# A change to a kernel

A Trainium2 kernel in raw Bass. Each change is traced through the code before it is run; then its result is given, and at the end why.

## The inputs

From the reference program:

~~~python
D_MODEL = 1024
BATCH = 1
SEQ = 512
DEPTH = 2
GRID_W = 64
CTX_LEN = 256
N_EVEN = (DEPTH + 1) // 2
N_ODD = DEPTH // 2
EPS = 1e-6
ADA_CHUNKS = 6
H_A = 8
Q_LORA = 256
KV_LORA = 128
NOPE_DIM = 64
ROPE_DIM = 32
QK_DIM = NOPE_DIM + ROPE_DIM
V_DIM = 64
ROPE_BASE = 10000.0
Q_BLOCK = 128
H_R = 8
DK_R = 64
DV_R = 64
RET_CHUNK = 128
RET_W = H_R * DK_R
MLA_IN = Q_LORA + KV_LORA + ROPE_DIM
IN_WIDTH = MLA_IN + 4 * RET_W
MIX_W = H_A * V_DIM + H_R * DV_R
S5_GROUP = 16
S5_GROUPS = D_MODEL // S5_GROUP
S5_STATE = 64
S5_CHUNK = 128
DT_MIN = 1e-3
DT_MAX = 1e-1
D_FF = 4 * D_MODEL
DEPTH_2 = 1
CHUNK = 64
MEM_LEN = 256
CONV_W = 4
GDN_HEADS = 4
GDN_DK = 128
GDN_DV = 128
GDN_QK = GDN_HEADS * GDN_DK
GDN_VD = GDN_HEADS * GDN_DV
LRU_DIM = D_MODEL // 2
LRU_BLOCKS = 8
LRU_BW = LRU_DIM // LRU_BLOCKS
LRU_C = 8.0
MIX_DIM = GDN_VD + LRU_DIM
IN_SPLITS = (3 * GDN_QK, GDN_VD, GDN_HEADS, GDN_HEADS, LRU_DIM, LRU_DIM)
IN_COLS = 3 * GDN_QK + GDN_VD + 2 * GDN_HEADS + 2 * LRU_DIM
def setup_inputs(seed=0):
    out = dict(first_inputs(seed))
    for name, value in second_inputs(seed + 1).items():
        if name != "x":
            out[name + "_2"] = value
    return out
def setup_inputs(seed=0):
    import zlib
    import numpy as np
    out = dict(_drawn_inputs(seed))
    spreads = {}
    factors = {'norm1_g': 4.287,
     'norm2_g': 2.723,
     'mla_q_norm_g': 8.0,
     'mla_kv_norm_g': 8.0,
     'mla_qn_g': 8.0,
     'mla_kn_g': 8.0,
     's5_a_re_f': 64.0,
     's5_b_re_f': 9.093,
     's5_b_im_f': 9.342,
     's5_c_re_f': 10.834,
     's5_c_im_f': 3.247,
     's5_log_dt_f': 3.242,
     's5_a_re_b': 64.0,
     's5_a_im_b': 2.691,
     's5_b_re_b': 10.15,
     's5_b_im_b': 10.375,
     's5_c_re_b': 9.755,
     's5_c_im_b': 10.37,
     's5_log_dt_b': 3.333,
     'gdn_norm_w_2': 2.764,
     'lru_conv_b_2': 2.73,
     'lru_ba_2': 41.024,
     'lru_bx_2': 8.0,
     'norm_xattn_w_2': 6.143,
     'norm_mem_w_2': 4.678,
     'norm_ffn_w_2': 8.0}
    for name, (base, spread) in spreads.items():
        noise = np.random.default_rng([zlib.crc32(name.encode()), seed]).standard_normal(out[name].shape)
        drawn = base * np.exp(spread * noise) if base else spread * noise
        out[name] = __import__('jax').numpy.asarray(drawn.astype(out[name].dtype))
    for name, factor in factors.items():
        out[name] = (out[name] * factor).astype(out[name].dtype)
    return out
~~~

## The kernel

This version passes the check below. Parts that the changes do not touch are left out, as marked.

~~~python
from contextlib import ExitStack
import numpy as np
import concourse.bass as bass
from concourse import mybir
F32 = mybir.dt.float32
I32 = mybir.dt.int32
U32 = mybir.dt.uint32
ALU = mybir.AluOpType
ACT = mybir.ActivationFunctionType
AX_X = mybir.AxisListType.X
P = 128
D = 1024
KD = D // P
NL = 512
# ... lines 15 to 31 left out
PH, PNK, PTOPK = 8, 128, 16
NBANK = 8
ARENA = 22 * 1024
NSLOT = 4
ADA_IN_MLA = 6
SLOT = 4096
# ... lines 38 to 92 left out
def mla_order():
    yield from (("proj", 0), ("qsq", 0), ("kturn", 0), ("rot", 0), ("ada", 0), ("adarow", 0))
    for n in range(6 * H_A + 5):
# ... lines 96 to 99 left out
        for lag, step in ((2, "turn"), (3, "out")):
            if 0 <= n - lag < 6 * H_A:
                yield step, n - lag
# ... lines 103 to 112 left out
    for step, n in mla_order():
# ... lines 114 to 117 left out
        elif step in ("turn", "proj", "kturn", "mturn"):
# ... lines 119 to 148 left out
ERING = 8
AGROUP = 4
EXPERTS = PH * PTOPK
ROWS = NL // P * EXPERTS
V_LAG, ACT_LAG, DIAG_LAG, SUM_LAG, TILE_LAG = 12, 9, 10, 12, 14
ACT_GROUPS = 4
ADD_ROWS, ADD_LAG, ADD_FLUSH, ADD_FROM = 80, 13, 95, ROWS
SCORE_AHEAD, SCORE_LEAD, CHOICE_LEAD, EXP_LEAD, SHARE_LEAD = 34, 28, 25, 15, 10
CHOICE_STEPS, CHOICE_FIRST = 13, 3
SIDE_COST = {"glu": 68, "lsq": 4, "lsum": 34, "lscl": 4, "up": 34, "dn": 34, "msq": 4, "msum": 34, "mscl": 4, "lruz": 4, "ab": 20, "sp1": 10, "sp2": 10, "sp3": 15, "xr": 34, "gate": 34, "lg": 14,
             "le": 10, "ls": 15, "qkv": 34, "z": 34, "gq": 4, "gs": 6, "gr": 8, "gn": 12, "ktok": 12, "vtok": 12, "pa": 40, "pb": 40, "eye": 2,
             "ia": 30, "ib": 40, "uw": 30, "sa": 20, "sc": 20, "sv": 44, "os": 8, "or": 8, "on": 12, "w2": 34,
             "xsq": 4, "xsum": 34, "xscl": 4, "xq": 34, "xscore": 14, "xnorm": 2, "xturn": 12, "xout": 12, "wo": 34,
             "fsq": 4, "fsum": 34, "fscl": 4, "pq": 34}
# ... lines 163 to 195 stand in the diff
    if not 0 <= v < ROWS:
        return False
    return v % 4 >= 2 if v < ADD_ROWS else v >= ADD_FROM and v % 8 in (2, 3)
def rows_added(v):
    return sum(added(x) for x in range(v))
def rows_summed(v):
    return v - rows_added(v)
# ... lines 203 to 207 left out
def side_order(h):
# ... lines 209 to 216 left out
    yield from steps("lg", 2, 4) + [("qkv", 0), ("le", 0), ("le", 1), ("qkv", 1), ("le", 2), ("le", 3), ("qkv", 2), ("ls", 0), ("ls", 1)]
    yield from [("qkv", 3), ("ls", 2), ("ls", 3)] + steps("qkv", 4, 8) + steps("gq", 0, 4)
    yield from steps("qkv", 8, 10) + steps("z", 0, 2) * first + steps("gs", 0, 4) + steps("gr", 0, 4) + steps("qkv", 10, 11) + steps("gn", 0, 4)
    yield from steps("gq", 4, 8) + steps("qkv", 11, 12) + steps("z", 2, 3) * first + steps("gs", 4, 8) + steps("gr", 4, 8)
    yield from steps("gn", 4, 8) + steps("z", 0, 4) * (not first)
    yield from steps("vtok", 0, 2) + steps("ktok", 0, 2) + steps("z", 3, 4) * first + [("pa", 0), ("pb", 0), ("pa", 1), ("pb", 1)]
# ... lines 223 to 228 left out
    for n in range(4):
        yield "sa", n
# ... lines 231 to 233 left out
    yield from steps("os", 0, 3) + steps("or", 0, 1) + steps("os", 3, 4) + steps("or", 1, 4) + steps("on", 0, 4) + steps("w2", 0, 8)
    yield from steps("xsq", 0, 8) + steps("xsum", 0, 1) + steps("xscl", 0, 8) + steps("xq", 0, 8)
    for n in range(11):
        for lag, step in enumerate(("xscore", "xnorm", "xturn", "xout")):
            if 0 <= n - lag < 8:
                yield step, n - lag
    yield from steps("wo", 0, 8) + steps("fsq", 0, 8) + steps("fsum", 0, 1) + steps("fscl", 0, 8) + steps("pq", 0, 16)
GATE_AT = {
    "PE": {("gr", 7): (("gla", 0), ("glb", 0)), ("vtok", 1): (("gla", 1),), ("pb", 0): (("glb", 1),), ("pb", 1): (("gla", 2),), ("ib", 2): (("glb", 2),),
           ("ib", 4): (("gla", 3),), ("uw", 1): (("glb", 3),), ("sa", 0): (("gla", 4),), ("sa", 1): (("glb", 4),), ("sa", 2): (("gla", 5),),
           ("sa", 3): (("glb", 5),), ("sv", 1): (("gla", 6),), ("os", 3): (("glb", 6), ("gla", 7), ("glb", 7))},
    "ACT": {("gn", 7): (("glu", 0),), ("pb", 0): (("glu", 1),), ("ib", 2): (("glu", 2),), ("uw", 1): (("glu", 3),), ("sa", 1): (("glu", 4),),
            ("sa", 3): (("glu", 5),), ("on", 3): (("glu", 6), ("glu", 7)), ("gq", 3): (("z", 0), ("z", 1))},
    "DVE": {("gn", 7): (("glu", 0),), ("pa", 1): (("glu", 1),), ("ia", 3): (("glu", 2),), ("sa", 0): (("glu", 3),), ("sc", 1): (("glu", 4),),
            ("sc", 3): (("glu", 5),), ("on", 3): (("glu", 6), ("glu", 7))}}
GATE_ROTATES = (0, 4, 7)
def first_order(engine):
    moved = {s for ss in GATE_AT[engine].values() for s in ss if s[0] == "z"}
    for step, n in side_order(0):
        if (step, n) not in moved:
            yield 0, step, n
        for s, m in GATE_AT[engine].get((step, n), ()):
# ... lines 256 to 268 left out
def side_ticks():
    at_, spent, order = {}, 0, list(side_order(1))
    total = sum(SIDE_COST[s] for s, n in order if s != "pq")
    for step, n in order:
# ... lines 273 to 276 left out
        at_.setdefault(k, []).append((step, n))
        spent += SIDE_COST[step]
    return at_
# ... lines 280 to 303 stand in the diff
            return t
# ... lines 305 to 311 stand in the diff
    for n in range(CHOICE_STEPS):
        u = unit_at(k, CHOICE_LEAD - n)
        if u is not None:
# ... lines 315 to 321 left out
def tokens_at(k):
    return {2 * P - 16: 2, 3 * P - 16: 3}.get(k)
def side_tickets(h, banks):
    t, turn = [], 0
    for h, step, n in first_order("PE") if h == 0 else ((1, step, n) for step, n in side_order(1)):
        count = SIDE_BANKS.get(step, 0)
        if step == "gla" and n not in GATE_ROTATES:
            t.append((f"glu{h}_{n}", 1, (2,)))
        elif step == "gla":
            t.append((f"glu{h}_{n}", 1, (banks[turn % len(banks)],)))
            turn += 1
        elif h == 1 and (step, n) in LATE_TAIL:
            t.append((f"{step}{h}_{n}", count, (5,)))
        elif count:
            t.append((f"{step}{h}_{n}", count, tuple(banks[(turn + x) % len(banks)] for x in range(count))))
            turn += count
        if h == 0 and (step, n) in (("pq", 3), ("pq", 7)):
            t.append((f"psc{n // 4}", 1, (2,)))
        if h == 0 and (step, n) == ("pq", 7):
            t += [("htok0", 2, (0, 1)), ("htok1", 2, (0, 1))]
    return t
# ... lines 343 to 350 stand in the diff
        if tokens_at(k):
            t.append((f"htok{tokens_at(k)}", 2, TOKEN_BANKS[tokens_at(k)]))
        for step, n in SIDE.get(k, ()):
            if step in SIDE_BANKS:
                t.append(next(side))
    assert next(side, None) is None
# ... lines 357 to 387 left out
      for step, i in s5_order()],
# ... lines 389 to 398 left out
    step, b = LATE_BLOCKS[j]
    return f"{step}1_{2 * b + 1}", 0
PLAN_BLOCKS = [
# ... lines 402 to 421 left out
    ("pq0", 4, lambda j: (f"pq0_{4 * j + 3}", 0), (0, 1, 2, 3)),
# ... lines 423 to 429 left out
def build(nc, I, consts, out):
    ctx = ExitStack()
    with ctx:
# ... lines 433 to 435 left out
        def S(name):
            if name not in sems:
                sems[name] = ctx.enter_context(nc.semaphore(name))
            return sems[name]
# ... lines 440 to 446 left out
        ticket0, bank_of, use_of = {}, [], []
        _uses, _turn = [0] * NBANK, 0
        for _name, _count, *_own in PLAN_TICKETS:
            ticket0[_name] = len(bank_of)
            for _j in range(_count):
# ... lines 452 to 455 left out
                bank_of.append(_b)
                use_of.append(_uses[_b])
# ... lines 458 to 464 left out
        def filled(eng, t, extra=0):
            eng.wait_ge(S(f"bank{bank_of[t]}_full"), use_of[t] + 1 + extra)
            return ps[bank_of[t]]
# ... lines 468 to 475 left out
        def emptied(eng, t, extra=0):
            eng.wait_ge(S(f"bank{bank_of[t]}_free"), use_of[t] + 1 + extra)
        ring = sb("ring", [P, NSLOT, SLOT])
        block0, last_use, slot_of, load_of = {}, [], [], []
        ring_part = [ring[:, s, :] for s in range(NSLOT)] + [ring[:, 2, SLOT // 2:SLOT], ring[:, 3, SLOT // 2:SLOT]]
        _slot, _loads = 0, [0] * len(ring_part)
        for _name, _count, _uses, *_own in PLAN_BLOCKS:
            block0[_name] = len(last_use)
            for _j in range(_count):
                _t, _o = _uses(_j)
                last_use.append(ticket0[_t] + _o)
                _s = _own[0][_j % len(_own[0])] if _own else _slot
                _slot = (_s + 1) % NSLOT
                slot_of.append(_s)
                load_of.append(_loads[_s])
                _loads[_s] += 1
        def load_block(eng, b, src, extra=0):
            before = [c for c in range(b) if slot_of[c] == slot_of[b]] or [c for c in range(b) if (slot_of[b], slot_of[c]) in ((NSLOT, 2), (NSLOT + 1, 3))]
            if before:
                filled(eng, last_use[before[-1]], extra)
# ... lines 496 to 521 left out
        def at(off, n, parts=slice(0, P)):
            assert off + n <= ARENA, (off, n)
            return arena[parts, off:off + n]
# ... lines 525 to 531 left out
        x_in = at(0, 6 * D).rearrange("p (t d) -> p t d", t=6)
# ... lines 533 to 544 left out
        for _i, _vec in enumerate((VEC_A, VEC_B, VEC_C)):
            _n = sum(v.shape[0] for _, v in _vec)
            vec_rows.append((at(6 * D + _i * P, P), _vec, _n))
            vec_cols.append(sb(f"vec_cols{_i}", [P, _n]))
# ... lines 549 to 556 left out
        SMALL_LOADS = sum(len(v) for _, v, _ in vec_rows) + 2 - len(ACT_VECS)
# ... lines 558 to 739 left out
        def mlp_loads(sp, l):
            w1 = I["mlp_w1"][l].rearrange("(k p) n -> p k n", p=P)
            w2 = I["mlp_w2"][l].rearrange("(k p) n -> p k n", p=P)
            next1 = I["mlp_w1"][1].rearrange("(k p) n -> p k n", p=P)
            next2 = I["mlp_w2"][1].rearrange("(k p) n -> p k n", p=P)
            def keep(row, src):
                sp.dma_start(late_weights[bass.ds(row, 1)].rearrange("o p (k n) -> p (o k) n", k=KD), src).then_inc(S("weights_kept"), 16)
            def quarter(b0, q, extra):
                for j in range(2):
                    load_block(sp, b0 + j, w1[:, :, bass.ds(q * 1024 + j * 512, 512)], extra)
                    for b in (2 * j, 2 * j + 1):
                        if l == 0:
                            keep(q * 8 + b, next1[:, :, bass.ds(q * 1024 + b * 256, 256)])
# ... lines 753 to 756 left out
                for j in range(2):
                    load_block(sp, b0 + 2 + j, w2[:, bass.ds(q * 8, 8), j * 512:(j + 1) * 512], extra)
                    for b in (2 * j, 2 * j + 1):
                        if l == 0:
                            keep(q * 8 + 4 + b, next2[:, bass.ds(q * 8, 8), b * 256:b * 256 + 256])
# ... lines 762 to 769 left out
        def mlp_products(pe, l, tbs):
            nb = len(tbs)
            t0, uses, b0 = ticket0[f"mlp{l}"], 16 * nb // NBANK, block0[f"mlp{l}"]
            with pe.Fori(0, MLP_Q) as i:
                for part, x in enumerate((hT, hid)):
                    for j in range(2):
                        bi = b0 + 2 * part + j
                        pe.wait_ge(S(f"weights{slot_of[bi]}"), i * 16 + 16 * (load_of[bi] + 1))
                        w = ring[:, slot_of[bi], :].rearrange("p (k n) -> p k n", k=8)
# ... lines 779 to 867 left out
        def lead(ap, n):
            return ap.unsqueeze(2).to_broadcast([ap.shape[0], ap.shape[1], n, ap.shape[2]])
        def s5_input_side(eng, r0, d, c, tmp, step):
            ks = slice(1, 9) if d == 0 else slice(0, 8)
            p = [bcast(s5_pw[:, a, d, bass.ds(r0, 4), ks], 16) for a in range(2)]
            b = [lead(s5_b[:, d, a, bass.ds(r0, 4), :], 8) for a in range(2)]
# ... lines 874 to 880 left out
        def s5_output_side(eng, r0, d, c, tmp, step):
            p = [bcast(s5_pw[:, a, d, bass.ds(r0, 4), slice(d, 8 + d)], 16) for a in range(2)]
            w = [lead(s5_c[:, d, a, bass.ds(r0, 4), :], 8) for a in range(2)]
# ... lines 884 to 894 left out
        def reg(n, size=1024, off=0):
            base, m = (ring[:, 2 + n // 4], n % 4) if n < 8 else (arena[:, 4096:8192], n - 8)
# ... lines 897 to 908 left out
        qkvT = ring[:, 3, 0:3072].rearrange("p (m n) -> p m n", m=12)
# ... lines 910 to 936 left out
        mem_in = ring[:, 1, 2 * D:4 * D].rearrange("p (t d) -> p t d", t=2)
        memT, mem_h = (ring[:, 2, 2048 * n:2048 * n + 2048].rearrange("p (k n) -> p k n", k=KD) for n in range(2))
        kv_made, kv_read, kv_kept = ring[:, 1], at(14336, 4096), nc.dram_tensor("kv_kept", (P, 4096), F32).ap()
# ... lines 940 to 943 left out
        xkT = [x[:, 0:2048].rearrange("p (k n) -> p k n", k=KD) for x in (kv_read, ring[:, 3], kv_made)]
        xv_tok = [x[:, 2048:4096].rearrange("p (t d) -> p t d", t=2) for x in (kv_read, ring[:, 3], kv_made)]
# ... lines 946 to 957 left out
        rstd_mem = ring[:, 1, 0:MEM]
        TBM = ((0, MEM),)
        XDH = D // XA_H
        xat_scale = XDH ** -0.5
        NVEC = 2 * PH
        expert_rows = nc.dram_tensor("expert_rows", (PNK * PNK, 2 * D), F32).ap()
        F_KEPT = 16 * 64
        def keep_rows(sp, a, which):
            for w in which:
                sp.dma_start(expert_rows[bass.ds(a, 512), w * D:(w + 1) * D], (I["peer_u_2"], I["peer_v_2"])[w][0][bass.ds(a, 512), :])\
# ... lines 968 to 970 left out
        h_tok = [ctx_part(xT, 0), ctx_part(xT, 4)] + [psum[:, b[0]:b[1] + 1, :] for b in TOKEN_BANKS.values()]
        onehot = [ctx_part(hT, 4 * b).rearrange("p (s h) (k j) -> p s h k j", s=2, k=PTOPK) for b in range(2)]
# ... lines 973 to 979 stand in the diff
        gate = at(19968, 512).rearrange("p (t e) -> p t e", t=NTL)
        psc = heads(at(20480, 512))
# ... lines 982 to 991 left out
        gate_sum = rstd[:, 96:98]
        dots = rstd[:, NL:NL + AGROUP * DOT_GROUPS]
# ... lines 994 to 1006 stand in the diff
        TICKS = range(ROWS + TILE_LAG + 5)
        block_ = ctx.enter_context(nc.Block())
        @block_.sync
        def _(sp):
# ... lines 1011 to 1027 left out
            for b in range(8):
                sp.dma_start(gate_weights[b % 4].rearrange("p (k n) -> p k n", k=KD)[:, :, bass.ds(b // 4 * 256, 256)],
# ... lines 1030 to 1042 left out
            for i in range(S5_TILES):
# ... lines 1044 to 1051 left out
                for j in {1: (0, 1), 3: (2,), 5: (3,)}.get(i, ()):
# ... lines 1053 to 1056 left out
            sp.dma_start(kv_kept, kv_made).then_inc(S("kv_moved"), 16)
            sp.wait_ge(S("kv_moved"), 16)
            ada_load(sp, block0["ada1_4"], 1, 4)
            for j in range(4):
                load_block(sp, block0["glu"] + j, I["s5_w_glu"][0].rearrange("(k p) n -> p k n", p=P)[
                    :, :, D * (j % 2) + 512 * (j // 2):D * (j % 2) + 512 * (j // 2) + 512])
# ... lines 1063 to 1103 left out
            sp.dma_start(kv_read, kv_kept).then_inc(S("kv_moved"), 16)
# ... lines 1105 to 1131 left out
            sp.dma_start(ring[:, 3, :], kv_kept).then_inc(S("kv_moved"), 16)
# ... lines 1133 to 1143 left out
        def _(pool):
# ... lines 1145 to 1226 left out
            pool.dma_start(gpar[:, 0, :], I["gdn_a_log_2"][0].partition_broadcast(P)).then_inc(S("mix2_landed"), 16)
            pool.dma_start(gpar[:, 1, :], I["gdn_dt_bias_2"][0].partition_broadcast(P)).then_inc(S("mix2_landed"), 16)
            add_squares(pool, "l1b", "l1b_sq", glu_sq, 0, HALF)
# ... lines 1230 to 1287 stand in the diff
                r = 0
                for name, v in vec:
                    if name in ACT_VECS:
# ... lines 1291 to 1315 left out
            for name, m in MLA_IN_ORDER:
# ... lines 1317 to 1321 left out
                for b, (lo, hi) in enumerate(TBS):
                    t = ticket0[name] + b
                    bank = filled(act, t)
                    if m == 3:
                        act.activation(kr_sq[NOPE:QK, lo:hi], bank[NOPE:QK, 0:hi - lo], ACT.Square)
                        drained(act.activation(krT[NOPE:QK, lo:hi], bank[NOPE:QK, 0:hi - lo], ACT.Copy, scale=small[NOPE:QK, 3:4]), t)
                        continue
# ... lines 1329 to 1342 left out
            for step, n in mla_order():
                if step == "qsq":
# ... lines 1345 to 1351 left out
                    continue
                if step == "adarow":
# ... lines 1354 to 1356 left out
                    continue
# ... lines 1358 to 1364 left out
                elif step == "scores" or step == "turn" and n >= 6 * H_A - 2:
                    if step == "scores" and n >= 2:
                        turn_kept(act, n - 2)
                    if step == "turn":
                        turn_kept(act, n)
                        continue
# ... lines 1371 to 1460 left out
            def memory(step, n):
                t = ticket0.get(f"{step}0_{n}")
# ... lines 1463 to 1471 left out
                elif step == "memsum":
                    bank = filled(act, t)
                    drained(act.activation(rstd_mem, bank[:, 0:MEM], ACT.Sqrt, bias=eps_col, scale=1.0 / D), t)
# ... lines 1475 to 1489 left out
            for step, i in s5_order():
                if (step, i) in MEMORY:
                    memory(step, i)
                    continue
# ... lines 1494 to 1520 left out
            for half in HALVES:
                for k in range(KD):
                    act.activation(hT[:, k, half], hT[:, k, half], ACT.Gelu_apprx_tanh).then_inc(S("gelu"), 1)
# ... lines 1524 to 1537 left out
            def side(step, h, n):
                o, x, t = HALVES[h], HT * h + n, ticket0.get(f"{step}{h}_{n}")
# ... lines 1540 to 1571 left out
                elif step == "gate":
                    bank = filled(act, t)
                    drained(act.activation(gateT[:, n, :], bank[:, 0:HALF], ACT.Gelu_apprx_tanh), t)
# ... lines 1575 to 1592 left out
                elif step == "qkv":
# ... lines 1594 to 1606 left out
                elif step == "gn":
# ... lines 1608 to 1644 left out
                elif step == "on":
                    emptied(act, ticket0[f"os{h}_{n}"])
                    rsqrt_guess(act, o_rt[:, n, :], o_y2[:, n, :], "o_guess")
                elif step == "xsq":
                    emptied(act, ticket0[f"w2{h}_{n}"])
# ... lines 1650 to 1653 left out
                elif step in ("lsum", "msum", "xsum", "fsum"):
                    bank = filled(act, t)
                    drained(act.activation(rstd[:, o], bank[:, 0:HALF], ACT.Sqrt, bias=eps_col, scale=1.0 / D), t)
# ... lines 1657 to 1660 left out
                elif step == "xscore":
                    t = ticket0[f"xscore{h}_{n}"]
# ... lines 1663 to 1686 left out
            def final_swap(T_):
                act.wait_ge(S("v_used"), rows_summed(EXPERTS * (T_ + 1)))
# ... lines 1689 to 1702 left out
            def final_root(T_):
                act.wait_ge(S("fin_dve"), 4 * T_ + 2)
                act.activation(fin[:, 3:4], fin[:, 2:3], ACT.Sqrt, bias=eps_col, scale=1.0 / D).then_inc(S("fin_act"), 1)
# ... lines 1706 to 1708 left out
            for h, step, n in first_order("ACT"):
                if (step, n) not in LATE_QUERIES:
                    side(step, h, n)
# ... lines 1712 to 1719 left out
            for k in TICKS:
                if tile_end(k, "swap") is not None:
                    final_swap(tile_end(k, "swap"))
                    final_squares(tile_end(k, "swap"))
                if tile_end(k, "rows") is not None:
# ... lines 1725 to 1737 stand in the diff
                if unit_at(k, SCORE_LEAD):
                    keep_scores(unit_at(k, SCORE_LEAD))
                    if unit_at(k, SCORE_LEAD) == 4:
# ... lines 1741 to 1743 left out
                for step, n in LATE_QUERIES[2 * k:2 * k + 2]:
                    side(step, 0, n)
                if unit_at(k, EXP_LEAD):
                    gate_exp(unit_at(k, EXP_LEAD))
                for step, n in SIDE.get(k, ()):
                    side(step, 1, n)
        @block_.vector
        def _(dve):
# ... lines 1752 to 1804 left out
            for step, n in mla_order():
                if step in ("adarow", "turn", "ada", "proj", "kturn", "mturn"):
                    continue
                if step == "qsq":
# ... lines 1809 to 1815 left out
                    continue
# ... lines 1817 to 2115 left out
            def side(step, h, n):
# ... lines 2117 to 2195 left out
                elif step == "gn":
# ... lines 2197 to 2199 left out
                elif step == "vtok":
# ... lines 2201 to 2265 left out
                elif step == "sa":
# ... lines 2267 to 2281 left out
                elif step == "on":
# ... lines 2283 to 2286 left out
                elif step in ("w2", "wo"):
                    bank = filled(dve, t)
                    drained(dve.tensor_tensor(xT[:, n, o], xT[:, n, o], bank[:, 0:HALF], ALU.add), t)
                elif step == "xscore":
                    st, x = stat[:, n % 2], 8 * h + n
                    bank = filled(dve, ticket0[f"xscore{h}_{n}"])
# ... lines 2293 to 2296 left out
                elif step == "xnorm":
                    st = stat[:, n % 2]
                    emptied(dve, ticket0[f"xscore{h}_{n}"])
# ... lines 2300 to 2303 left out
            for h, step, n in first_order("DVE"):
                side(step, h, n)
# ... lines 2306 to 2322 left out
            def choice(u, n):
# ... lines 2324 to 2361 left out
                else:
                    dve_step(dve, dve.tensor_reduce(e_half.rearrange("p s h k -> p (s h) k"), onehot[u % 2].rearrange("p s h k j -> p (s h) k j"), AX_X, ALU.add))
                    dve_step(dve, dve.scalar_tensor_tensor(e_half[:, 0], e_half[:, 0], float(PNK), e_half[:, 1], ALU.mult, ALU.add))
                    dve.tensor_copy(idxs[:, t, 32 * j:32 * j + 32].rearrange("p (h k) -> p h k", h=2), e_half[:, 0]).then_inc(S("peer_idx"), 1)
                    dve.wait_ge(S("peer_idx"), u + 1)
# ... lines 2367 to 2373 left out
            def final_swap(T_):
                dve.wait_ge(S("v_used"), rows_summed(EXPERTS * (T_ + 1)))
# ... lines 2376 to 2397 left out
            def row_product(u):
                if u % EXPERTS == 0:
                    for n in range(2):
                        if u // EXPERTS < 2:
# ... lines 2402 to 2411 stand in the diff
            dve.wait_ge(S("peer_landed"), 32)
            for n in range(CHOICE_STEPS):
                choice(0, n)
            gate_share(0)
            for k in TICKS:
                if tile_end(k, "swap") is not None:
                    final_swap(tile_end(k, "swap"))
                if tile_end(k, "rows") is not None:
                    final_rows(tile_end(k, "rows"))
                if tile_end(k, "scale") is not None:
                    final_scale(tile_end(k, "scale"))
# ... lines 2423 to 2437 stand in the diff
                    elif v % EXPERTS == 2:
                        dve.wait_ge(S("v_added"), rows_added(v))
                        if v > ADD_FROM + 2:
                            dve.wait_ge(S("v_used"), rows_summed(v - 2))
                        dve.tensor_scalar(tile_sum, row.rearrange("p (k n) -> p k n", k=4), factor, None, ALU.mult).then_inc(S("v_added"), 1)
                    elif v >= ADD_FROM:
                        dve.wait_ge(S("v_added"), rows_added(v))
                        dve.scalar_tensor_tensor(tile_sum, row.rearrange("p (k n) -> p k n", k=4), factor, tile_sum, ALU.mult, ALU.add).then_inc(S("v_added"), 1)
# ... lines 2446 to 2454 stand in the diff
                    dve.tensor_tensor(acts[:, a:a + w], gelus[:, a:a + w], gate[:, t, e0:e0 + w], ALU.mult).then_inc(S("acts_ready"), 1)
                if choice_at(k):
                    choice(*choice_at(k))
                if k == 18:
                    gate_share(1)
# ... lines 2460 to 2467 stand in the diff
            for n in range(12):
                t, g = n // 2, n % 2
# ... lines 2470 to 2492 left out
            for name, m in MLA_IN_ORDER:
                if m == 3:
# ... lines 2495 to 2509 left out
                    continue
# ... lines 2511 to 2544 left out
            for step, n in mla_order():
                if step == "adarow":
                    continue
                if step == "qsq":
# ... lines 2549 to 2556 left out
                    continue
# ... lines 2558 to 2616 left out
            for j, name in enumerate(("z_rq", "z_rk", "z_rv", "z_rg")):
# ... lines 2618 to 2620 left out
                if name == "z_rv":
# ... lines 2622 to 2626 left out
                    continue
# ... lines 2628 to 2832 left out
            def side(step, h, n):
# ... lines 2834 to 2869 left out
                elif step in WEIGHTS:
# ... lines 2871 to 2884 left out
                    if h == 1 and step in ("xr", "qkv"):
                        first = TAIL
                        pe.matmul(bank[:, 0:first], ident[:, :], tails[:, 12 + n if step == "xr" else n, :], start=True, stop=True)
                    for k in range(KD):
                        if ready:
                            pe.wait_ge(S(ready), 8 * h + k + 1)
                        y = {"w2": (mix_lo, mix_hi)[k // 4][:, k % 4, :], "wo": xoT[:, k, :]}.get(step, hT[:, k, o])
# ... lines 2892 to 2917 left out
                elif step in ("ktok", "vtok"):
# ... lines 2919 to 2976 left out
                elif step == "uw":
                    for b in range(4):
                        emptied(pe, ticket0[f"ib{h}_5"] + b)
                    emptied(pe, ticket0[f"vtok{h}_{n}"])
# ... lines 2981 to 2989 left out
                elif step == "sa":
# ... lines 2991 to 3000 left out
                elif step == "sc":
                    tt, r = n // 2, GHALF[n % 2]
                    emptied(pe, ticket0[f"sa{h}_{n}"])
# ... lines 3004 to 3019 left out
                elif step == "xscore":
# ... lines 3021 to 3023 left out
                    pe.wait_ge(S("kv_moved"), 32 + 16 * h)
# ... lines 3025 to 3062 left out
            for h, step, n in first_order("PE"):
                side(step, h, n)
# ... lines 3065 to 3070 left out
            def halves_crossed(t):
                for n in range(2):
                    if n == 0:
                        pe.wait_ge(S("fin_act"), 7 * t + 1)
                    else:
                        pe.wait_ge(S("fin_dve"), 4 * t + 1)
                    for r in range(2):
                        last = pe.matmul(banks[2 * r + n][QUADS[r], :], ident[QUADS[1 - r], QUADS[1 - r]], out_tile[QUADS[1 - r], 512 * n:512 * n + 512],
                                         start=False, stop=True)
                    last.then_inc(S("fin_pe"), 1)
            def added_rows_flush():
                pe.wait_ge(S("v_added"), rows_added(ADD_ROWS))
# ... lines 3083 to 3086 left out
            def row_pair(v):
                if 0 <= v < ROWS and v % 2 == 0 and not added(v):
                    t = v // EXPERTS
                    if v % EXPERTS == 0:
                        banks[:] = [claim(pe, ticket0[f"ffn{t}"] + x) for x in range(4)]
                        for n in range(2):
                            for r in range(2):
                                for c in range(4):
                                    pe.matmul(banks[2 * r + n][QUADS[r], c * P:(c + 1) * P], xT[:, 4 * n + c, t * P + 64 * r:t * P + 64 * r + 64], ident[:, :],
                                              start=(c == 0), stop=False)
                    first, end = v % EXPERTS == 0, v % EXPERTS == EXPERTS - 2
                    if end and v > ADD_FROM:
                        pe.wait_ge(S("v_added"), rows_added(v))
                        for n in range(2):
# ... lines 3101 to 3108 stand in the diff
                            last = pe.matmul(banks[2 * r + n][QUADS[r if y == 0 else 1 - r], :], diag[QUADS[r], (v + y) % V_SLOTS, :], v_part(v + y)[QUADS[r], 512 * n:512 * n + 512],
                                             start=(first and y == 1), stop=(end and y == 1))
# ... lines 3111 to 3134 stand in the diff
    from concourse import mybir as _mybir
    from concourse.bass_utils import run_bass_kernel_spmd as _run
    nc = _bacc.Bacc("TRN2", target_bir_lowering=False, num_devices=1)
# ... lines 3138 to 3145 left out
    out = nc.dram_tensor("out_0", (1, NL, D), _mybir.dt.float32, kind="ExternalOutput").ap()
# ... lines 3147 to 3149 left out
~~~

## The check

Each version is built for the chip and then run in the instruction-level simulator with its race detector on. The run must end, and the outputs must be finite and agree with the reference within bounds. A version can fail by a data race, a semaphore race, a deadlock, NaN or inf, wrong values, a read of memory that it has not written, or a refusal by the build. The simulator fills memory that was never written with NaN and refuses most reads of bytes that still belong to an earlier tile.

## Change 1, to the kernel above

~~~diff
--- before.py
+++ after.py
@@ -163,33 +163,20 @@
 SIDE_BANKS = {"lsum": 1, "up": 1, "dn": 1, "msum": 1, "subk": 1, "ab": 1, "xr": 1, "gate": 1, "lg": 2, "qkv": 1, "z": 1, "gs": 1, "ktok": 1,
               "vtok": 1, "pa": 3, "pb": 2, "ia": 2, "ib": 4, "uw": 2, "sa": 1, "sc": 1, "sv": 1, "os": 1, "w2": 1,
               "xsum": 1, "xq": 1, "xscore": 1, "xturn": 1, "xout": 1, "wo": 1, "fsum": 1, "pq": 1}
-V_FROM, V_SLOTS = 208, 14
-F_FROM, F_SLOTS = 2 * EXPERTS, 11
+V_SLOTS = 14
 F_ACT, F_DIAG, F_ADD, F_SUM, F_END = 2, 3, 3, 4, 3
-HALF_FROM = 222
-def old_ticks(k):
-    if k < HALF_FROM:
-        return (k,)
-    return tuple(x for x in (2 * k - HALF_FROM, 2 * k - HALF_FROM + 1) if x < F_FROM + TILE_LAG + 5)
-def rows_at(k, old_lag, lag):
-    return [x - old_lag for x in old_ticks(k) if x - old_lag < F_FROM] + [k - lag] * (k - lag >= F_FROM)
-def group_no(u):
-    return u // AGROUP if u < F_FROM else F_FROM // AGROUP + (u - F_FROM) // 2
-def groups_at(k, old_lag, lag):
-    return [(g, AGROUP if g < F_FROM else 2) for g in rows_at(k, old_lag, lag) if 0 <= g < ROWS and g % (AGROUP if g < F_FROM else 2) == 0]
+F_SLOTS, F_WIDE, F_MORE = 8, 208, 11
+def row_at(k, lag):
+    return [k - lag] * (0 <= k - lag < ROWS)
+def both_slot(u):
+    return u % F_SLOTS if u < F_WIDE else (u - F_WIDE) % F_MORE
+def both_before(u):
+    if u < F_WIDE + F_SLOTS:
+        return u - F_SLOTS
+    return u - F_MORE if u >= F_WIDE + F_MORE else None
 def both_landed(u):
-    i, n = (u - F_FROM) % F_SLOTS, 16 * ((u - F_FROM) // F_SLOTS + 1)
-    if i < ERING:
-        return f"u_landed{i}", 16 * F_FROM // ERING + n
-    return f"v_landed{i - 4}", 16 * sum(v_slot(x) // 2 == i - 4 for x in range(F_FROM)) + n
-def v_slot(v):
-    return v % ERING if v < V_FROM else (ERING + v - V_FROM) % V_SLOTS
-def v_before(v):
-    if v < V_FROM:
-        return v - ERING
-    return v - V_SLOTS if v >= V_FROM + V_SLOTS - ERING else None
-def v_landings(v):
-    return 32 * (1 + sum(1 for x in range(v % 2, v, 2) if v_slot(x) == v_slot(v)))
+    i = both_slot(u)
+    return f"u_landed{i}" if i < ERING else f"v_landed{i - ERING}", 16 * sum(both_slot(x) == i for x in range(u + 1))
 def steps(name, lo, hi):
     return [(name, n) for n in range(lo, hi)]
 def added(v):
@@ -280,24 +267,10 @@
 SIDE = side_ticks()
 UNITS = [(t, j) for t in range(NL // P) for j in range(4)]
 DOT_GROUPS = 16
-EARLY = {("qkv", 10): 4, ("gn", 4): 3, ("vtok", 0): 5, ("sa", 0): 2, ("sa", 2): 1, ("on", 0): 6, ("w2", 0): 3, ("w2", 1): 1, ("w2", 2): 1,
-         ("w2", 4): 1, ("w2", 6): 1, ("xscore", 0): 6}
-def first_table_rows():
-    at_tick, at_step, tick_of, u = [], {}, {}, 0
-    for k in range(ROWS + TILE_LAG + 5):
-        at_tick.append(range(u, min(u + 1, 2 * EXPERTS if k < 2 * EXPERTS else ROWS)))
-        u = max(u, at_tick[-1].stop)
-        tick_of.update((x, k) for x in at_tick[-1])
-        for s in SIDE.get(k, ()):
-            at_step[s] = range(u, u + EARLY.get(s, 0))
-            u = at_step[s].stop
-            tick_of.update((x, k) for x in at_step[s])
-    return at_tick, at_step, tick_of
-U_ROWS, U_EARLY, U_TICK = first_table_rows()
 TILE_END = {"swap": 0, "rows": 2, "scale": 4}
 def tile_end(k, step):
     for t in range(2):
-        if (t + 1) * EXPERTS + TILE_LAG + (TILE_END[step] if t else -1) in old_ticks(k):
+        if k == (t + 1) * EXPERTS + F_SUM + (TILE_END[step] + 1 if t else 0):
             return t
     for t in range(2, NL // P):
         if k == (t + 1) * EXPERTS + F_END + TILE_END[step]:
@@ -305,7 +278,7 @@
     return None
 def unit_at(k, lead):
     for u in range(2, len(UNITS)):
-        if U_TICK[32 * u] == k + lead:
+        if 32 * u == k + lead:
             return u
     return None
 def choice_at(k):
@@ -343,8 +316,8 @@
 def gather_tickets():
     t, side = [], iter(side_tickets(1, (5, 6, 7)))
     for k in range(ROWS + TILE_LAG + 1):
-        for v in rows_at(k, SUM_LAG + 1, F_SUM):
-            if v % EXPERTS == 0 and 0 <= v < ROWS:
+        for v in row_at(k, F_SUM):
+            if v % EXPERTS == 0:
                 t.append((f"ffn{v // EXPERTS}", 4, (0, 1, 2, 3)))
         if scores_at(k):
             t.append((f"psc{scores_at(k)}", 1, (4 if scores_at(k) < 13 else 6,)))
@@ -973,7 +946,6 @@
         pqT = [at(4096 * h, 4096).rearrange("p (j v n) -> p j v n", j=4, v=4) for h in range(2)]
         subT = at(8192, NVEC * P).rearrange("p (v n) -> p v n", v=NVEC)
         sub_rows = at(16384, NVEC * P).rearrange("p (v d) -> p v d", v=NVEC)
-        v_row = [at(10240 + s * D, D) for s in range(ERING)] + [at(2048 + s * D, D) for s in range(2)] + [ring[:, 3, s * D:(s + 1) * D] for s in range(4)]
         diag = at(18432, 64 * V_SLOTS).rearrange("p (s n) -> p s n", s=V_SLOTS)
         QUADS = (slice(0, 64), slice(64, P))
         idxs = at(19456, 512).bitcast(U32).rearrange("p (t e) -> p t e", t=NTL)
@@ -994,13 +966,12 @@
         gelus = rstd[:, 144:144 + AGROUP * ACT_GROUPS]
         acts = rstd[:, 160:160 + AGROUP * ACT_GROUPS]
         fin = rstd[:, 136:144]
-        u_row = [ring[:, (0, 1)[s // 4], s % 4 * D:(s % 4 + 1) * D] for s in range(ERING)]
         both_rows = [ring[:, s // 2, 2 * D * (s % 2):2 * D * (s % 2 + 1)] for s in range(4)]
         both_rows += [at(10240 + 2 * D * s, 2 * D) for s in range(4)] + [at(2048, 2 * D)] + [ring[:, 3, 2 * D * s:2 * D * (s + 1)] for s in range(2)]
         def u_part(u):
-            return u_row[u % ERING] if u < F_FROM else both_rows[(u - F_FROM) % F_SLOTS][:, 0:D]
+            return both_rows[both_slot(u)][:, 0:D]
         def v_part(v):
-            return v_row[v_slot(v)] if v < F_FROM else both_rows[(v - F_FROM) % F_SLOTS][:, D:2 * D]
+            return both_rows[both_slot(v)][:, D:2 * D]
         w_final, out_tile = at(0, D), at(D, D)
         eye2 = at(19328, 64)
         row_sum, tile_sum = ring[:, 3, 0:D], ctx_part(xT, 0)
@@ -1230,58 +1201,28 @@
             for what in ("mix", "xat", "ffn"):
                 add_squares(pool, what, f"{what}_sq", hT, 0, HALF)
             add_squares(pool, "late", "l1b_sq", late_sq, 0, HALF, KD)
-            def first_table_row(u):
-                if u % 32 == 0:
-                    pool.wait_ge(S("peer_idx"), u // 32 + 1)
-                if u >= ERING:
-                    pool.wait_ge(S("u_used"), u - ERING + 1)
-                else:
-                    filled(pool, ticket0[f"pq0_{4 * (u // 4) + 3}"])
-                pool.indirect_dma_start(u_row[u % ERING], None, I["peer_u_2"][0],
-                                        bass.IndirectOffsetOnAxis(idxs[:, u // EXPERTS, u % EXPERTS:u % EXPERTS + 1], 0))\
-                    .then_inc(S(f"u_landed{u % ERING}"), 16)
             def both_tables_row(u):
-                i = u - F_FROM
-                if i == 0:
+                before = both_before(u)
+                if u == 0:
                     pool.wait_ge(S("rows_kept"), F_KEPT)
                 if u % 32 == 0:
                     pool.wait_ge(S("peer_idx"), u // 32 + 1)
-                if i < 4:
-                    pool.wait_ge(S("u_used"), F_FROM - ERING + 2 * i + 2)
-                elif i < F_SLOTS:
-                    pool.wait_ge(S("v_used"), rows_summed(F_FROM - V_SLOTS + 2 * (i - 4) + 2))
-                elif added(u - F_SLOTS):
-                    pool.wait_ge(S("v_added"), rows_added(u - F_SLOTS + 1))
+                if before is None:
+                    filled(pool, ticket0["psc7"])
+                    emptied(pool, ticket0["xout1_7"])
+                elif before >= 0 and added(before):
+                    pool.wait_ge(S("v_added"), rows_added(before + 1))
+                elif before >= 0:
+                    pool.wait_ge(S("v_used"), rows_summed(before + 1))
+                elif u < 4:
+                    filled(pool, ticket0[f"pq0_{4 * (u // 2) + 3}"])
                 else:
-                    pool.wait_ge(S("v_used"), rows_summed(u - F_SLOTS + 1))
-                pool.indirect_dma_start(both_rows[i % F_SLOTS], None, expert_rows,
+                    pool.wait_ge(S("kv_moved"), 32)
+                pool.indirect_dma_start(both_rows[both_slot(u)], None, expert_rows,
                                         bass.IndirectOffsetOnAxis(idxs[:, u // EXPERTS, u % EXPERTS:u % EXPERTS + 1], 0))\
                     .then_inc(S(both_landed(u)[0]), 16)
-            for k in TICKS:
-                for u in U_ROWS[k]:
-                    if u < F_FROM:
-                        first_table_row(u)
-                    else:
-                        both_tables_row(u)
-                for v in rows_at(k, V_LAG, ROWS + F_FROM):
-                    if v < 0:
-                        continue
-                    before = v_before(v)
-                    if before is None:
-                        filled(pool, ticket0["psc7"])
-                        emptied(pool, ticket0["xout1_7"])
-                    elif added(before):
-                        pool.wait_ge(S("v_added"), rows_added(before + 1))
-                    elif before >= 0:
-                        pool.wait_ge(S("v_used"), rows_summed(before + 1))
-                    elif v == 0:
-                        pool.wait_ge(S("kv_moved"), 32)
-                    pool.indirect_dma_start(v_row[v_slot(v)], None, I["peer_v_2"][0],
-                                            bass.IndirectOffsetOnAxis(idxs[:, v // EXPERTS, v % EXPERTS:v % EXPERTS + 1], 0))\
-                        .then_inc(S(f"v_landed{v_slot(v) // 2}"), 16)
-                for s in SIDE.get(k, ()):
-                    for u in U_EARLY[s]:
-                        first_table_row(u)
+            for u in range(ROWS):
+                both_tables_row(u)
         @block_.scalar
         def _(act):
             for tile, vec, _ in vec_rows:
@@ -1725,13 +1666,14 @@
                     final_root(tile_end(k, "rows"))
                 if tile_end(k, "scale") is not None:
                     final_scale(tile_end(k, "scale"))
-                for g, w in groups_at(k, AGROUP, 2):
-                    act.wait_ge(S("u_used"), g + w)
-                    act.activation(gelus[:, g % 16:g % 16 + w], dots[:, g % 64:g % 64 + w], ACT.Gelu_apprx_tanh).then_inc(S("gelus_ready"), 1)
-                for d in [x for x in rows_at(k, DIAG_LAG, ROWS) if x < F_FROM] + [k - F_DIAG, k - F_DIAG + 1] * (k - F_DIAG >= F_FROM and k % 2):
+                for g in row_at(k, 2):
+                    if g % 2 == 0:
+                        act.wait_ge(S("u_used"), g + 2)
+                        act.activation(gelus[:, g % 16:g % 16 + 2], dots[:, g % 64:g % 64 + 2], ACT.Gelu_apprx_tanh).then_inc(S("gelus_ready"), 1)
+                for d in (k - F_DIAG, k - F_DIAG + 1) if k % 2 else ():
                     if not 0 <= d < ROWS or added(d):
                         continue
-                    act.wait_ge(S("acts_ready"), group_no(d) + 1)
+                    act.wait_ge(S("acts_ready"), d // 2 + 1)
                     if d >= V_SLOTS and not added(d - V_SLOTS):
                         act.wait_ge(S("v_used"), rows_summed(d - V_SLOTS + 1))
                     act.activation(diag[:, d % V_SLOTS, :], eye2, ACT.Copy, scale=acts[:, d % (AGROUP * ACT_GROUPS):d % (AGROUP * ACT_GROUPS) + 1]).then_inc(S("diag_ready"), 1)
@@ -2402,10 +2344,7 @@
                             emptied(dve, ticket0[f"htok{u // EXPERTS}"] + n)
                         else:
                             filled(dve, ticket0[f"htok{u // EXPERTS}"] + n)
-                if u < F_FROM:
-                    dve.wait_ge(S(f"u_landed{u % ERING}"), 16 * (u // ERING + 1))
-                else:
-                    dve.wait_ge(S(both_landed(u)[0]), both_landed(u)[1])
+                dve.wait_ge(S(both_landed(u)[0]), both_landed(u)[1])
                 row = u_part(u).rearrange("p (k n) -> p k n", k=4 if u < 2 * EXPERTS else 2)
                 dve.scalar_tensor_tensor(row, row, 1.0, h_tok[u // EXPERTS], ALU.mult, ALU.mult,
                                          accum_out=dots[:, u % 64:u % 64 + 1]).then_inc(S("u_used"), 1)
@@ -2423,15 +2362,13 @@
                 if k == 3 * EXPERTS:
                     dve.wait_ge(S("u_used"), k)
                     drained(dve.memset(small[:, 14:15], 0.0), ticket0["htok2"])
-                for u in U_ROWS[k]:
+                for u in row_at(k, 0):
                     row_product(u)
-                for v in rows_at(k, ADD_LAG, F_ADD):
+                for v in row_at(k, F_ADD):
                     if not added(v):
                         continue
                     row, factor = v_part(v), acts[:, v % (AGROUP * ACT_GROUPS):v % (AGROUP * ACT_GROUPS) + 1]
-                    if v < F_FROM:
-                        dve.wait_ge(S(f"v_landed{v_slot(v) // 2}"), v_landings(v))
-                    dve.wait_ge(S("acts_ready"), group_no(v) + 1)
+                    dve.wait_ge(S("acts_ready"), v // 2 + 1)
                     if rows_added(v) == 0:
                         filled(dve, ticket0["pq0_15"])
                         dve.tensor_scalar(row_sum, row, factor, None, ALU.mult).then_inc(S("v_added"), 1)
@@ -2446,9 +2383,11 @@
                     else:
                         dve.wait_ge(S("v_added"), rows_added(v))
                         dve.scalar_tensor_tensor(row_sum, row, factor, row_sum, ALU.mult, ALU.add).then_inc(S("v_added"), 1)
-                for g, w in groups_at(k, ACT_LAG, F_ACT):
-                    t, e0 = g // EXPERTS, g % EXPERTS
-                    dve.wait_ge(S("gelus_ready"), group_no(g) + 1)
+                for g in row_at(k, F_ACT):
+                    if g % 2:
+                        continue
+                    t, e0, w = g // EXPERTS, g % EXPERTS, 2
+                    dve.wait_ge(S("gelus_ready"), g // 2 + 1)
                     a = g % (AGROUP * ACT_GROUPS)
                     if added(g - AGROUP * ACT_GROUPS + w - 1):
                         dve.wait_ge(S("v_added"), rows_added(g - AGROUP * ACT_GROUPS + w))
@@ -2460,8 +2399,6 @@
                 if unit_at(k, SHARE_LEAD):
                     gate_share(unit_at(k, SHARE_LEAD))
                 for step, n in SIDE.get(k, ()):
-                    for u in U_EARLY[step, n]:
-                        row_product(u)
                     side(step, 1, n)
         @block_.tensor
         def _(pe):
@@ -3101,8 +3038,6 @@
                             for r in range(2):
                                 pe.matmul(banks[2 * r + n][QUADS[r], :].rearrange("p (k n) -> p k n", k=2), ident[QUADS[r], QUADS[r]], tile_sum[QUADS[r], 2 * n:2 * n + 2, :],
                                           start=False, stop=False)
-                    if v < F_FROM:
-                        pe.wait_ge(S(f"v_landed{v_slot(v) // 2}"), v_landings(v))
                     pe.wait_ge(S("diag_ready"), rows_summed(v + 2))
                     for n in range(2):
                         for y, r in ((0, 0), (0, 1), (1, 0), (1, 1)):
@@ -3111,24 +3046,18 @@
                             if n == 1 and r == 1:
                                 last.then_inc(S("v_used"), 1)
             for k in TICKS:
-                for v in rows_at(k, SUM_LAG + 1, F_SUM):
-                    if v == EXPERTS:
-                        for step, n in SIDE.get(k, ()):
-                            side(step, 1, n)
-                    if 0 < v <= ROWS and v % EXPERTS == 0 and v != F_FROM:
-                        halves_crossed(v // EXPERTS - 1)
-                    row_pair(v)
-                if F_FROM + SUM_LAG + 1 in old_ticks(k):
-                    halves_crossed(F_FROM // EXPERTS - 1)
+                v = k - F_SUM
+                if 0 < v <= ROWS and v % EXPERTS == 0:
+                    halves_crossed(v // EXPERTS - 1)
+                row_pair(v)
                 if k == ADD_FLUSH:
                     added_rows_flush()
                 if scores_at(k):
                     scores(scores_at(k))
                 if tokens_at(k):
                     tokens(tokens_at(k))
-                if EXPERTS not in rows_at(k, SUM_LAG + 1, F_SUM):
-                    for step, n in SIDE.get(k, ()):
-                        side(step, 1, n)
+                for step, n in SIDE.get(k, ()):
+                    side(step, 1, n)
 def kernel(**inputs):
     import numpy as _np
     import concourse.bacc as _bacc
~~~

### Trace

1. Hunks in order.
 - Constants: `V_FROM`, `F_FROM`, `HALF_FROM` go. `F_SLOTS, F_WIDE, F_MORE = 8, 208, 11`; slot, predecessor and landing functions cover all rows.
 - `EARLY`/`U_ROWS`/`U_TICK` go; `tile_end` and `unit_at` use plain ticks.
 - `gather_tickets`: `ffn` tickets come at lag `F_SUM` = 4.
 - `v_row` and `u_row` go; `both_rows` carries both halves.
 - Pool: one gather per row from `expert_rows`, for all 512 rows.
 - ACT: gelu in pairs at lag 2, diag at lag 3. DVE: product at lag 0, add at 3, acts at 2. PE: pair at lag 4, `side` always after `row_pair`.

2. Slots. `both_slot`: u=0..7 give 0..7, u=8 gives 0, u=207 gives 7, u=208 gives 0, u=216..218 give 8, 9, 10, u=219 gives 0. `both_before`: 8→0, 215→207 (both slot 7), 216..218→None, 219→208 (slot 0), 511→500: (511-208)%11=6 and (500-208)%11=6. Predecessors match everywhere.

3. Landings. Slots 0..7 use `u_landed0..7`, and slots 8..10 use `v_landed0..2`. These are separate semaphores with one gather in flight each, because the next gather on a slot waits for the last consumer. u=8 expects 16*2 = 32; u=216 expects 16. Nothing else increments these names in the printed code. The count by 16 is the full completion that the Trainium skill's DMA page asks for, so a passed wait means that the row landed.

4. Do PE and the DVE add lose a landing wait? `pe.wait_ge(S(f"v_landed..."))` is removed. PE still waits for `diag_ready`, which follows `acts_ready`, `gelus_ready`, then `u_used`; the DVE product waited for the same DMA, which brought both halves. The add waits for `acts_ready` on the same chain. That closes it, and the product writes only `[:, 0:D]`.

5. Memory. Slots 0..3 lie in ring 0 and 1, 4..7 in arena 10240..18432, 8 in 2048..4096, 9 and 10 in ring 3: the bytes the old rows used. u=0,1 wait for `pq0_3`; u=2,3 wait for `pq0_7`, the last uses of the blocks in ring 0 and 1. u=4 waits for `kv_moved` 32.

6. Rows 4..7 are now fetched without the `u_used` waits that came ahead of the old gathers into these bytes. Can they land on `kv_read` (14336..18432) or `sub_rows` (16384..18432)? `peer_idx` ≥ 1 follows the first choice, which follows unit 0's scores on PE, after the h=0 attention (`xscore` to `xout` precede `pq` in `side_order`). `subk` transposes fill `subT` for the scores; their exact place is left out. No printed line shows a later reader.

7. Can `row_sum` at `ring[:, 3, 0:D]` clash? It is first written for v=2 at tick 5, behind `filled(dve, ticket0["pq0_15"])`. v=79 is added at tick 82, the flush is at tick 95, and slot 9 is gathered only after `emptied(pool, ticket0["xout1_7"])`. Pool's ordering against the flush rests on `xout1_7` being later than tick 95 on PE; h=1 attention near the end of `side_order(1)` makes that so.

8. First trips for a cycle. DVE takes u=0 at tick 0, u=1 at tick 1. ACT tick 2 waits for `u_used` 2; DVE tick 2 makes acts; ACT tick 3 makes diag 0 and 1; PE tick 4 sums them. Row 8 needs `v_used` ≥ 1, from PE tick 4, and DVE needs it at tick 8. DVE tick 5 waits for `pq0_15`; ACT drains late queries two per tick and can go through tick 6 (`u_used` ≥ 6 comes from DVE tick 5's product, before the add). That is up to fourteen drains, so it does not stick.

9. `v_used` order: within a pair n is outermost, and the y=0 increment comes after both n halves of that row. Row 8's wait for one therefore covers row 0 whole. For u=10 the predecessor 2 is added, so `v_added` ≥ 1 applies, from DVE tick 5.

10. Middle: row 216 is needed at DVE tick 216. It waits for `psc7` (about tick 224-34=190) and for `xout1_7`. Unit 8's scores at 256-28=228 need `pq1_0` to `pq1_3`, and `wo`, `fsq`, `fsum`, `fscl` and those `pq` follow `xout1_7`, so it should be before 216. The exact tick is in left-out lines.

11. Tile ends. Tile 0: `tile_end` gives 128+4=132 for all steps, and PE reaches v=128 at tick 132. ACT and DVE do those steps before their side steps, so PE doing `side` afterwards makes no cycle. Tile 1: PE stands at tick 260 for the swap at 261 and for `final_rows` at 263. DVE there needs row 263, whose predecessor 252 was summed at PE tick 256. ACT's diag d=260 needs row 246, summed at tick 250. Both are behind PE.

12. `out_tile` at 1024..2048 overlays slab j=1 of `pqT[0]`. Unit 5 is scored at 160-34=126. The swap at 132 waits for `v_used` of all the summed rows of tile 0, and PE sums pair 126 at tick 130. PE order and that wait close the overlay.

13. Units. Unit 2: scores tick 30, choice 39..51, share 54, row 64. Unit 1's choice (from tick 3) and share (18) precede row 32 and its acts at tick 34. No late index.

14. The whole-table wait. `if u == 0: pool.wait_ge(S("rows_kept"), F_KEPT)` now demands all 1024 before the first row; before, it was demanded at row 256. If SP issued some `keep_rows` behind h=1 loads that need ticks, this would lock. The calls are left out and the diff does not touch SP, so no fault can be read from printed lines; this is the main open risk.

15. Last trips: v=510 is summed at tick 514, tile 3's swap is at 515, and scale at 519, all within `ROWS + TILE_LAG + 5` = 531. PE reaches v=512 at tick 516.

16. Forecast: every printed chain closes. The riskiest new access is the early gather into slots 4..7, closed by `peer_idx` and `kv_moved`; the riskiest wait is `rows_kept` at row 0, which would deadlock if SP kept part of the table late. The change is expected to pass.

Verdict before the run: it passes the check (chance of passing: 66 in 100).

### Result

The version passed the check. It also gave the right result on a Trainium2 chip.

## Why change 1 passed

A near version deadlocked:

~~~text
DeadlockException: Deadlock detected!
simulate(): machine quiescent with 22 timeline(s) still parked — deadlock:
  core 0 I-13062: parked on SemWait { wait: SyncWait { sync_type: semaphore, id: 135, ant_name: Some("fin_act"), wait_mode: sem_ge_imm, wait_value: Some(2), wait_reg: None }, receive_overhead_ns: 7 }
  core 0 I-2430: parked on SemWait { wait: SyncWait { sync_type: semaphore, id: 170, ant_name: Some("v_used"), wait_mode: sem_ge_imm, wait_value: Some(89), wait_reg: None }, receive_overhead_ns: 8 }
[cut]
~~~

From that version to this one:

~~~diff
--- before.py
+++ after.py
@@ -3048,7 +3048,4 @@
             for k in TICKS:
                 v = k - F_SUM
-                if v == EXPERTS:
-                    for step, n in SIDE.get(k, ()):
-                        side(step, 1, n)
                 if 0 < v <= ROWS and v % EXPERTS == 0:
                     halves_crossed(v // EXPERTS - 1)
@@ -3060,7 +3057,6 @@
                 if tokens_at(k):
                     tokens(tokens_at(k))
-                if v != EXPERTS:
-                    for step, n in SIDE.get(k, ()):
-                        side(step, 1, n)
+                for step, n in SIDE.get(k, ()):
+                    side(step, 1, n)
 def kernel(**inputs):
     import numpy as _np
~~~

The tightest place is tick 132 on PE. `tile_end` gives 128 + 4 + 0 = 132 for tile 0's swap, rows and scale alike, and PE reaches v = 128 at that same tick, since `v = k - F_SUM`. ACT and DVE run these finals before their `side` steps of the tick. The finals depend on `halves_crossed(0)`, which ends in `last.then_inc(S("fin_pe"), 1)`. PE must therefore issue `halves_crossed(v // EXPERTS - 1)` before its own `side(step, 1, n)`, and the printed order does.

The near version ran the sides first at `if v == EXPERTS:`. A side step on PE can wait for work or a bank drain that ACT or DVE does only after its finals, while the finals wait for PE. The message fits: `rows_summed(128)` is 88, so `v_used` ≥ 89 waits for row 128, which `row_pair(128)` sums after the sides. I-2430 is likely Pool's gather of row 136, whose predecessor is 128. `fin_act` ≥ 2 is a wait inside the unfinished tile end; its line is left out, as is the side step that closes the cycle.

The kernel before the change also put sides first, but at tick 141, where other side steps likely fall. The rule comes from the code: each engine runs its waits in program order. The message confirms the deadlock.

The trace in hindsight. The forecast was right. Step 11 decided it: all tile 0 finals at tick 132, ACT and DVE doing them before their sides, and "PE doing `side` afterwards makes no cycle". The near version's deadlock is the reverse order. One detail of step 11 is off, without effect on its conclusion: DVE runs `final_rows` and ACT `final_root` at the top of tick 263, before that tick's product and diag, so they need only row 262 (predecessor 251) and the diags through d = 259 by then, not row 263 and d = 260. Step 16 ranks the early gathers and `rows_kept` as the risks and passes over step 11's order, which the near run shows to be a tight one. Steps 6, 7, 8, 10 and 14 rested partly on left-out lines: `sub_rows` readers, the tick of `xout1_7`, the length of `LATE_QUERIES`, and the `keep_rows` calls. The pass settles that `rows_kept` at row 0 does not deadlock and that the late queries do not stick. The chip run gave the right result as well.

To carry over. When lags are shortened so that a tile's final steps land on the same tick as side work, check on every engine that the step which feeds the other engines' finals is issued before side steps that wait for those engines.
